# A change to a kernel

A Trainium2 kernel in Tile. Each change is traced through the code before it is run; then its result is given, and at the end why.

## The inputs

From the reference program:

~~~python
D_MODEL = 1024
BATCH = 1
SEQ = 1024
DEPTH = 1
CHUNK = 64
Q_BLOCK = 128
POOL_WINDOWS = (2, 4, 8, 16)
N_POOL_GROUPS = len(POOL_WINDOWS)
POOL_GROUP_DIM = D_MODEL // 8
POOL_DIM = N_POOL_GROUPS * POOL_GROUP_DIM
N_HEADS = 8
HEAD_DIM = D_MODEL // 16
V_HEAD_DIM = 2 * HEAD_DIM
QK_DIM = N_HEADS * 2 * HEAD_DIM
V_DIM = N_HEADS * V_HEAD_DIM
IN_DIM = POOL_DIM + 2 * QK_DIM + V_DIM
D_FF = 4 * D_MODEL
N_BRANCHES = 2
EPS = 1e-6
kernel_name = "hybrid_pool_diffattn_gated_encoder"
_drawn_inputs = setup_inputs
def setup_inputs(seed: int = 0) -> dict:
    key = jax.random.key(seed)
    ks = jax.random.split(key, 20)
    f32 = jnp.float32
    def nrm(k, shape, fan_in):
        return jax.random.normal(k, shape, f32) * (fan_in ** -0.5)
    def gain(k, shape):
        return 1.0 + 0.05 * jax.random.normal(k, shape, f32)
    return {
        "x": jax.random.normal(ks[0], (BATCH, SEQ, D_MODEL), f32),
        "g_mix": gain(ks[1], (DEPTH, D_MODEL)),
        "w_in": nrm(ks[2], (DEPTH, D_MODEL, IN_DIM), D_MODEL),
        "w_pool_grp": nrm(ks[3], (DEPTH, N_POOL_GROUPS, POOL_GROUP_DIM, POOL_GROUP_DIM), POOL_GROUP_DIM),
        "pool_scale": gain(ks[4], (DEPTH, POOL_DIM)),
        "g_q": gain(ks[5], (DEPTH, HEAD_DIM)),
        "g_k": gain(ks[6], (DEPTH, HEAD_DIM)),
        "lambda_qk": 0.1 * jax.random.normal(ks[7], (DEPTH, 4, HEAD_DIM), f32),
        "g_sub": gain(ks[8], (DEPTH, V_HEAD_DIM)),
        "w_branch_pool": nrm(ks[9], (DEPTH, POOL_DIM, D_MODEL), POOL_DIM),
        "w_branch_attn": nrm(ks[10], (DEPTH, V_DIM, D_MODEL), V_DIM),
        "w_gate": nrm(ks[11], (DEPTH, D_MODEL, N_BRANCHES * D_MODEL), D_MODEL),
        "b_gate": 0.01 * jax.random.normal(ks[12], (DEPTH, N_BRANCHES * D_MODEL), f32),
        "w_out": nrm(ks[13], (DEPTH, D_MODEL, D_MODEL), D_MODEL),
        "g_ffn": gain(ks[14], (DEPTH, D_MODEL)),
        "w_up": nrm(ks[15], (DEPTH, D_MODEL, D_FF), D_MODEL),
        "w_down": nrm(ks[16], (DEPTH, D_FF, D_MODEL), D_FF),
    }
def setup_inputs(seed=0):
    import zlib
    import numpy as np
    out = dict(_drawn_inputs(seed))
    spreads = {}
    factors = {'pool_scale': 2.671, 'g_q': 2.828, 'g_k': 2.782, 'g_sub': 2.739, 'b_gate': 8.0}
    for name, (base, spread) in spreads.items():
        noise = np.random.default_rng([zlib.crc32(name.encode()), seed]).standard_normal(out[name].shape)
        drawn = base * np.exp(spread * noise) if base else spread * noise
        out[name] = __import__('jax').numpy.asarray(drawn.astype(out[name].dtype))
    for name, factor in factors.items():
        out[name] = (out[name] * factor).astype(out[name].dtype)
    return out
~~~

## The kernel

This version passes the check below. Parts that the changes do not touch are left out, as marked.

~~~python
from contextlib import ExitStack, contextmanager
import concourse.bass as bass
import concourse.tile as tile
from concourse import mybir
from concourse.masks import make_identity
from concourse._compat import with_exitstack
F32 = mybir.dt.float32
F32R = mybir.dt.float32r
I32 = mybir.dt.int32
AF = mybir.ActivationFunctionType
ALU = mybir.AluOpType
AX = mybir.AxisListType
PSUM = bass.MemoryType.PSUM
DRAM = bass.MemoryType.DRAM
P = 128
S = 1024
D = 1024
NT = S // P
NK = D // P
H = 8
HD = 64
POOLD = 512
WINDOWS = (2, 4, 8, 16)
EPS = 1e-6
MASKED = 1.0e30
BIG = 3.0e38
LAMBDA_INIT = 0.2
N_U, N_W, N_RAW, N_V = 11, 8, 2, 6
N_FW, N_FR, N_FO = 4, 2, 2
N_Q, N_QN = 3, 2
N_Z, N_S, N_T, N_F = 2, 2, 2, 1
N_YU = 5
N_QKVW = 8 * H
N_AHEAD_B, N_AHEAD_A = 5, 3
PREP_AT = (2, 4, 6, 8)
START = "x0 g x1 w0 w1 w2u w3u n0 s0p s1 x2 s2p s3 x3 p"
NX = [-2, -1, 0, 0, 0, 1, 2, 3]
LX = [-2, -2, -2, -2, 0, 0, 1, 1]
FU = 170
LO = "DPPDDPDP"
N_SC = 8
N_GP = 2
G_ROW, N_WARM, N_WARM2 = 96, 4, 1
FIRST_ACT = (
    "sq0 sq1 w0h T00h w1h T02h w2h T01h w3h T03h w4h T10h w5h T12h w6h T11h w7h T13h "
    "sq2 gc sq3 sq4 zq00 V00h T20h T22h T21h T23h lx zq01 V01h di T30h T32h gate00h gate01h"
)
FIRST_DVE = (
    "hn00 hn01 rs1 w0l T00l hn10 T02l hn11 T01l w3l T03l w4l T10l T12l w6l T11l T13l rs2 hn20 hn21 rs3 "
    "zr00 gg V00l qn00 T20l T22l hn30 hn31 T21l T23l rs4 lp ls nl zr01 V01l hn40 hn41 T30l T32l"
)
FIRST_PE = "z000"
G_DIST, G_COLS = 1, 2
O = "B1 C2 H6 D3 R7 E4 F5 W-2 A0"
ORDER = [(w[0], int(w[1:])) for w in O.split()]
G_FIRST, G_Z = 9, 10
LATE = 700
N_OP, N_E1, N_E2, N_R1, N_R2 = 8, 11, 6, 4, 3
@with_exitstack
def encoder_kernel(
    ctx: ExitStack,
    tc: tile.TileContext,
    x: bass.AP,
    g_mix: bass.AP,
    w_in: bass.AP,
    w_pool_grp: bass.AP,
    pool_scale: bass.AP,
    g_q: bass.AP,
    g_k: bass.AP,
    lambda_qk: bass.AP,
    g_sub: bass.AP,
    w_branch_pool: bass.AP,
    w_branch_attn: bass.AP,
    w_gate: bass.AP,
    b_gate: bass.AP,
    w_out: bass.AP,
    g_ffn: bass.AP,
    w_up: bass.AP,
    w_down: bass.AP,
    out: bass.AP,
):
    nc = tc.nc
    x, out = x[0], out[0]
    w_in, w_gate, w_out = w_in[0], w_gate[0], w_out[0]
    w_branch_pool, w_branch_attn = w_branch_pool[0], w_branch_attn[0]
    w_up, w_down, w_pool_grp = w_up[0], w_down[0], w_pool_grp[0]
    const = ctx.enter_context(tc.tile_pool(name="const", bufs=1))
    units = ctx.enter_context(tc.tile_pool(name="units", bufs=1))
    dram = ctx.enter_context(tc.tile_pool(name="dram", bufs=1, space=DRAM))
    mix = ctx.enter_context(ExitStack())
    hp0 = [mix.enter_context(tc.tile_pool(name=f"hp0{i}", bufs=4)) for i in "ab"]
    hp1 = [mix.enter_context(tc.tile_pool(name=f"hp1{i}", bufs=4)) for i in "ab"]
    wpool = mix.enter_context(tc.tile_pool(name="wpool", bufs=1))
    rpool = mix.enter_context(tc.tile_pool(name="rpool", bufs=N_RAW))
    fp = mix.enter_context(tc.tile_pool(name="fp", bufs=1))
    attn = mix.enter_context(ExitStack())
    fq = attn.enter_context(tc.tile_pool(name="fq", bufs=1))
    up = attn.enter_context(tc.tile_pool(name="up", bufs=N_U))
    ps_z = mix.enter_context(tc.tile_pool(name="ps_z", bufs=N_Z, space=PSUM))
    ps_f = mix.enter_context(tc.tile_pool(name="ps_f", bufs=N_F, space=PSUM))
    hcount = [0, 0]
    def htile(shape, dt, name, th):
        hcount[th] += 1
        return (hp1 if th else hp0)[(hcount[th] - 1) // 4 % 2].tile(shape, dt, tag="H", name=name)
    def ut(shape, dt, name):
        return up.tile(shape, dt, tag="U", name=name)
    def raw(shape, name):
        return rpool.tile(shape, F32, tag="raw", name=name)
    def f(ap):
        return ap.bitcast(F32)
    marks = {}
    def split(hi, lo, src, lo_eng=None, key=None):
        a = nc.scalar.copy(hi, src)
        b = (lo_eng or nc.vector).tensor_tensor(lo, src, f(hi), op=ALU.subtract)
        if key:
            marks[key + "h"], marks[key + "l"] = a.ins, b.ins
        return b
    def queue_behind(ins, first):
        tc.add_manual_dep(
            ins, first.name,
            mybir.DependencyInfo(mybir.DependencyClass.NoSync, mybir.DependencyReason.DATA),
            reason="issue order",
        )
    def in_turn(keys):
        keys = keys.split()
        for a, b in zip(keys, keys[1:]):
            queue_behind(marks[b], marks[a])
    def mm3(ps, lhs_hi, lhs_lo, rhs_hi, rhs_lo, first, last, more=False):
        kw = {"skip_group_check": True} if more else {}
        nc.tensor.matmul(ps, lhs_hi, rhs_hi, start=first, stop=False, **kw)
        nc.tensor.matmul(ps, lhs_hi, rhs_lo, start=False, stop=False, **kw)
        return nc.tensor.matmul(ps, lhs_lo, rhs_hi, start=False, stop=last, **kw).ins
    def wt(shape, name):
        return wpool.tile(shape, F32R, tag="W", name=name, bufs=N_W)
    def fw_tile(shape, name):
        return wpool.tile(shape, F32R, tag="fw", name=name, bufs=N_FW)
    def fo_tile(name):
        return fp.tile([P, 576], F32, tag="fo", name=name, bufs=N_FO)
    def fr_tile(shape, name):
        return fp.tile(shape, F32, tag="fr", name=name, bufs=N_FR)
    def fu_tile(name):
        return fq.tile([P, S], F32, tag="fu", name=name)
    def load_cols2(src, c0, name, tile_fn):
        rw = raw([P, 4, 2 * P], f"r{name}")
        nc.sync.dma_start(rw, src[0 : 4 * P, c0 : c0 + 2 * P].rearrange("(kk p) c -> p kk c", p=P))
        ws = []
        for j in range(2):
            w = tile_fn([P, 2, 4, P], f"w{name}_{j}")
            split(w[:, 0], w[:, 1], rw[:, :, j * P : (j + 1) * P], nc.gpsimd)
            ws.append([w])
        return ws
    def load_rows(src, r0, c0, name, tile_fn):
        rw = raw([P, 2, 512], f"r{name}")
        nc.sync.dma_start(rw, src[r0 : r0 + 2 * P, c0 : c0 + 512].rearrange("(kk p) c -> p kk c", p=P))
        ws = []
        for j in range(2):
            w = tile_fn([P, 2, 512], f"w{name}_{j}")
            split(w[:, 0], w[:, 1], rw[:, j, :])
            ws.append(w)
        return ws
    def proj_T(ps, ws, rhs, th, nk=NK):
        for k in range(nk):
            w = ws[k // 4]
            r_hi, r_lo = rhs(k, th)
            mm3(ps, w[:, 0, k % 4, :], w[:, 1, k % 4, :], r_hi, r_lo, k == 0, k == nk - 1)
        return ps
    def split_halves(rw, name, tile_fn):
        ts = []
        for th in range(2):
            t = tile_fn([P, 2, 512], F32R, f"{name}_{th}", th)
            split(t[:, 0, :], t[:, 1, :], rw[:, th * 512 : (th + 1) * 512])
            ts.append(t)
        return ts
    def load_split(src, r0, name, tile_fn):
        rw = raw([P, S], f"r{name}")
        loaded[name] = nc.sync.dma_start(rw, src[r0 : r0 + P, :]).ins
        return split_halves(rw, name, tile_fn)
    def y_scaled(d, rbs):
        rw = wpool.tile([P, S], F32, tag="W", name=f"ry{d}", bufs=N_W)
        nc.sync.dma_start(rw, y_dram[d * P : (d + 1) * P, :])
        n = S // len(rbs)
        for i, rb in enumerate(rbs):
            js = slice(i * n, (i + 1) * n)
            nc.sync.dma_start(rb, r_dram[d][js].partition_broadcast(P))
            nc.vector.scalar_tensor_tensor(rw[:, js], rw[:, js], gs, rb, op0=ALU.mult, op1=ALU.mult)
        return rw
    def pair(t):
        return t[:, 0, :], t[:, 1, :]
    def branch_pool(d, ws, ps_fn):
        gs_ = [gate_half(d, th) for th in range(2)]
        for th in range(2):
            ps = proj_T(ps_fn(f"bp{d}_{th}"), ws, lambda k, th: pair(ypT[k][th]), th, nk=4)
            nc.vector.tensor_tensor(mp[d, th], ps, gs_[th], op=ALU.mult)
    ones = units.tile([P, P], F32R, name="ones")
    nc.gpsimd.memset(f(ones), 1.0)
    identf = units.tile([P, P], F32, name="identf")
    make_identity(nc, identf)
    mhalf = const.tile([P, NT], F32, name="mhalf")
    nc.gpsimd.memset(mhalf, -0.5)
    inv = const.tile([P, 16], F32, name="inv")
    for i in range(16):
        nc.gpsimd.memset(inv[:, i : i + 1], 1.0 / (i + 1))
    cols = const.tile([P, 24], F32, name="cols")
    gs = const.tile([P, 1], F32, name="gs")
    zero = const.tile([P, 1], F32, name="zero")
    y_dram = dram.tile([D, S], F32, name="y_dram")
    r_dram = dram.tile([H, S], F32, name="r_dram")
    p_dram = dram.tile([POOLD, S], F32, name="p_dram")
    g_dram = dram.tile([2 * D, S], F32, name="g_dram")
    yd = dram.tile([S, D], F32, name="yd")
    def rsq(dst, ss, n, c):
        first = nc.vector.tensor_scalar(dst, ss, c, EPS, op0=ALU.mult, op1=ALU.add).ins
        nc.gpsimd.tensor_tensor(dst, dst, mhalf[:, :n], op=ALU.pow)
        return first
    def norm_transpose(xt, gb, t, dst, hn, small, banks, halves=False):
        th, c0 = t // 4, (t % 4) * P
        ss = small.tile([P, 1], F32, tag="ss", name=f"ss{t}", bufs=2)
        rs = small.tile([P, 1], F32, tag="rs", name=f"rs{t}", bufs=2)
        if halves:
            s1 = small.tile([P, 1], F32, tag="ss1", name=f"ss1{t}")
            marks[f"sq{t}"] = nc.scalar.activation(hn[:, 0:512], xt[:, 0:512], AF.Square, accum_out=ss).ins
            nc.vector.tensor_tensor_reduce(
                out=hn[:, 512:D], in0=xt[:, 512:D], in1=xt[:, 512:D],
                scale=1.0, scalar=D * EPS, op0=ALU.mult, op1=ALU.add, accum_out=s1,
            )
            nc.vector.tensor_scalar(rs, s1, ss, 1.0 / D, op0=ALU.add, op1=ALU.mult)
            nc.gpsimd.tensor_tensor(rs, rs, mhalf[:, 0:1], op=ALU.pow)
        else:
            marks[f"sq{t}"] = nc.scalar.activation(hn, xt, AF.Square, accum_out=ss).ins
            marks[f"rs{t}"] = rsq(rs, ss, 1, 1.0 / D)
        for j in range(2):
            js = slice(j * 512, (j + 1) * 512)
            marks[f"hn{t}{j}"] = nc.vector.scalar_tensor_tensor(
                hn[:, js], xt[:, js], rs, gb[j], op0=ALU.mult, op1=ALU.mult
            ).ins
            trp, trtag = banks[j % len(banks)]
            ps = trp.tile([P, 512], F32, tag=trtag, name=f"hps{t}_{j}")
            for i in range(4):
                k = 4 * j + i
                marks[f"tr{t}{k}"] = nc.tensor.transpose(
                    ps[:, i * P : (i + 1) * P], hn[:, k * P : (k + 1) * P], identf
                ).ins
            for i in range(2):
                kp = 2 * j + i
                src = ps[:, i * 256 : (i + 1) * 256].rearrange("p (a b) -> p a b", a=2)
                split(
                    dst[kp, th, 0][:, :, c0 : c0 + P], dst[kp, th, 1][:, :, c0 : c0 + P], src, key=f"T{t}{kp}"
                )
    def alloc_T(tile_fn, prefix, th):
        return {
            (kp, th, hl): tile_fn([P, 2, 512], F32R, f"{prefix}{kp}_{th}_{hl}", th)
            for kp in range(NK // 2)
            for hl in range(2)
        }
    with ExitStack() as ph:
        sq_pool = ph.enter_context(tc.tile_pool(name="sq", bufs=1))
        sp = ph.enter_context(tc.tile_pool(name="sp", bufs=1))
        ps_s = ph.enter_context(tc.tile_pool(name="ps_s", bufs=N_S, space=PSUM))
        ps_o = ph.enter_context(tc.tile_pool(name="ps_o", bufs=1, space=PSUM))
        ps_t = ph.enter_context(tc.tile_pool(name="ps_t", bufs=N_T, space=PSUM))
        def s1(shape, dt, name, tag, bufs=1):
            return sq_pool.tile(shape, dt, tag=tag, name=name, bufs=bufs)
        xs, x_loads = {}, []
        def utf(shape, name):
            return ut(shape, F32, name)
        def kv_tiles(h):
            K = [ut([P, 2, 512], F32R, f"K{h}_{i}") for i in range(2)]
            V = [ut([P, 4, 2, P], F32R, f"V{h}_{i}") for i in range(2)]
            KV[h] = (K, V)
        def load_x(t):
            xs[t] = ut([P, D], F32, f"x{t}")
            for c in range(0, D, 512 if t == 0 else D):
                e = c + 512 if t == 0 else D
                x_loads.append(nc.sync.dma_start(xs[t][:, c:e], x[t * P : (t + 1) * P, c:e]).ins)
        w_qkv = w_in[:, POOLD:].rearrange("(kk p) (s c) -> p kk s c", p=P, s=3)
        Wh = {}
        raws = {}
        def load_w(h, kp, raw_fn=raw):
            rw = raw_fn([P, 2, 384], f"rqkv{h}_{kp}")
            for i in range(2):
                marks[f"lw{h}{2 * kp + i}"] = nc.sync.dma_start(
                    rw[:, i, :].rearrange("p (s c) -> p s c", s=3),
                    w_qkv[:, 2 * kp + i, :, h * P : (h + 1) * P],
                ).ins
            raws[h, kp] = rw
        def norm_x(t):
            if t % 4 == 0:
                hT.update(alloc_T(htile, "hT", t // 4))
            if FU >> t & 1:
                hn = fu_tile(f"hn{t}")
            else:
                hn = ut([P, D], F32, f"hn{t}")
            banks = [(ps_t, "tr"), (ps_s, "sc")][: 2 if t < N_SC else 1]
            gb = g_ps if t < N_GP else [g_ps[0], gmb]
            norm_transpose(xs.pop(t), gb, t, hT, hn, sp, banks, t == 0)
        def split_w(h, kp, eng):
            rw = raws.pop((h, kp))
            for i in range(2):
                w = wt([P, 2, 384], f"wqkv{h}_{2 * kp + i}")
                if not h:
                    eng = nc.gpsimd if LO[2 * kp + i] == "P" else nc.vector
                split(w[:, 0, :], w[:, 1, :], rw[:, i, :], eng, "" if h else f"w{2 * kp + i}")
                Wh.setdefault(h, []).append(w)
        KV = {}
        hT = {}
        for w in START.split():
            if w[0] == "x":
                load_x(int(w[1]))
            elif w[0] == "n":
                norm_x(int(w[1]))
            elif w[0] == "w":
                load_w(0, int(w[1]), utf if w[2:] else raw)
            elif w[0] == "s":
                split_w(0, int(w[1]), nc.gpsimd if w[2:] else nc.vector)
            elif w[0] == "p":
                gqk = sp.tile([P, 2, HD], F32, name="gqk")
                with tc.issue_after(x_loads[-1]):
                    nc.sync.dma_start(gqk[:, 0, :], g_q[0].partition_broadcast(P))
                with tc.issue_after(x_loads[-1]):
                    nc.sync.dma_start(gqk[:, 1, :], g_k[0].partition_broadcast(P))
                lqk = s1([P, 4, HD], F32, "lqk", "oq")
                with tc.issue_after(x_loads[-1]):
                    nc.sync.dma_start(lqk, lambda_qk[0].partition_broadcast(P))
            elif w[0] == "g":
                gmb = sp.tile([P, 512], F32, name="gmb")
                g_row = fu_tile("g_row")
                nc.scalar.dma_start(g_row[G_ROW : G_ROW + 1, :], g_mix)
                nc.vector.memset(g_row[0:G_ROW, :], 0.0)
                warm = ps_s.tile([P, 512], F32, tag="sc", name="warm")
                for _ in range(N_WARM):
                    nc.tensor.matmul(warm[:, 0:P], f(ones), f(ones), start=True, stop=True)
                banks = (ps_o, "o"), (ps_f, "f")
                g_ps = [pool.tile([P, 512], F32, tag=tag, name=f"g_ps{tag}") for pool, tag in banks]
                for j, ps in enumerate(g_ps):
                    k = slice(0, G_ROW + 1)
                    nc.tensor.matmul(ps, f(ones)[k, :], g_row[k, j * 512 : (j + 1) * 512], start=True, stop=True)
                for _ in range(N_WARM2):
                    nc.tensor.matmul(warm[:, 0:P], f(ones), f(ones), start=True, stop=True)
        rows = sp.tile([32, P], F32, name="rows")
        nc.gpsimd.memset(rows, 0.0)
        with tc.issue_after(x_loads[-1]):
            nc.sync.dma_start(rows[0:16, :], b_gate[0].rearrange("(r p) -> r p", p=P))
            nc.sync.dma_start(rows[16:20, :], pool_scale[0].rearrange("(r p) -> r p", p=P))
            nc.sync.dma_start(rows[20:21, :], g_sub)
        dist = s1([P, S], F32, "dist", "dist")
        def distances():
            di = ut([P, S], I32, "di")
            nc.gpsimd.iota(di, pattern=[[-1, S]], base=S - P, channel_multiplier=1)
            marks["di"] = nc.scalar.activation(dist, di, AF.Abs).ins
            nc.gpsimd.memset(dist[0:64, S - 64 : S], MASKED)
        def columns():
            cols_ps = ps_t.tile([P, 512], F32, tag="tr", name="cols_ps")
            nc.tensor.transpose(cols_ps[:, 0:32], rows, identf[0:32, 0:32])
            nc.vector.tensor_copy(cols, cols_ps[:, 0:24])
            nc.vector.tensor_scalar(gs, cols[:, 20:21], 1.0 - LAMBDA_INIT, None, op0=ALU.mult)
        def small_params():
            marks["gg"] = nc.vector.scalar_tensor_tensor(
                gg, gqk[:, 0, :], HD ** -0.5, gqk[:, 1, :], op0=ALU.mult, op1=ALU.mult
            ).ins
            marks["lp"] = nc.vector.tensor_tensor(lp, lqk[:, 0:4:2, :], lqk[:, 1:4:2, :], op=ALU.mult).ins
            marks["ls"] = nc.vector.tensor_reduce(ls, lp, axis=AX.X, op=ALU.add).ins
            marks["lx"] = nc.scalar.activation(ls, ls, AF.Exp).ins
            marks["nl"] = nc.vector.scalar_tensor_tensor(
                nlam, ls[:, 1:2], -LAMBDA_INIT, ls[:, 0:1], op0=ALU.add, op1=ALU.subtract
            ).ins
        sq = sp.tile([P, 4, HD + 1], F32, name="sq")
        nc.gpsimd.memset(sq[:, :, HD : HD + 1], EPS)
        gg = sp.tile([P, HD], F32, name="gg")
        lp = sp.tile([P, 2, HD], F32, name="lp")
        ls = sp.tile([P, 2], F32, name="ls")
        nlam = sp.tile([P, 1], F32, name="nlam")
        st = {}
        ATs = {}
        Zs = {}
        SS = {}
        gghs = {}
        def head_start(h):
            gghs[h] = sp.tile([P, HD], F32, tag="ggh", name=f"ggh{h}", bufs=2)
            nc.gpsimd.tensor_scalar(gghs[h], gg, -(2.0 ** (h + 1)), None, op0=ALU.mult)
            kv_tiles(h)
            Zs[h] = sp.tile([P, 2, NT], F32, tag="Z", name=f"Z{h}", bufs=2)
            SS[h] = sp.tile([P, NT], F32, tag="SS", name=f"SS{h}", bufs=2)
        def stage_qkv(h, t):
            th, c0 = t // 4, (t % 4) * P
            z = ps_z.tile([P, 512], F32, tag="z", name=f"z{h}_{t}")
            st[h, t] = {"z": z}
            for k in range(NK):
                l_hi = hT[k // 2, th, 0][:, k % 2, c0 : c0 + P]
                l_lo = hT[k // 2, th, 1][:, k % 2, c0 : c0 + P]
                w = Wh[h][k]
                marks[f"z{h}{t}{k}"] = mm3(z[:, 0:384], l_hi, l_lo, w[:, 0, :], w[:, 1, :], k == 0, k == NK - 1)
                yield
        def stage_prep(h, t):
            th = t // 4
            V, ggh = KV[h][1], gghs[h]
            z = st[h, t]["z"]
            ms = sp.tile([P, 4], F32, tag="ms", name=f"ms{h}_{t}", bufs=3)
            key = f"{h}{t}"
            marks["zq" + key] = nc.scalar.activation(
                sq[:, :, 0:HD], z[:, 0:256].rearrange("p (a b) -> p a b", a=4), AF.Square, scale=HD ** -0.5
            ).ins
            marks["zr" + key] = nc.vector.tensor_reduce(ms, sq, axis=AX.X, op=ALU.add).ins
            nc.gpsimd.tensor_tensor(ms, ms, mhalf[:, 0:4], op=ALU.pow)
            split(V[th][:, t % 4, 0, :], V[th][:, t % 4, 1, :], z[:, 256:384], key="V" + key)
            qn = s1([P, 2, 2, HD], F32, f"qn{h}_{t}", "qn", N_QN)
            marks["qn" + key] = nc.vector.tensor_tensor(
                qn.rearrange("p m a b -> p a m b"),
                z[:, 0:256].rearrange("p (a m b) -> p a m b", a=2, m=2),
                ms.rearrange("p (a m) -> p a m", a=2).unsqueeze(3).broadcast_to([P, 2, 2, HD]),
                op=ALU.mult,
            ).ins
            nc.gpsimd.tensor_tensor(
                qn[:, :, 1, :], qn[:, :, 1, :], ggh.unsqueeze(1).broadcast_to([P, 2, HD]), op=ALU.mult
            )
            st[h, t] = {"qn": qn}
            yield
        def stage_qkT(h, t):
            th, c0 = t // 4, (t % 4) * P
            K, qn = KV[h][0][th], st[h, t]["qn"]
            tr = ps_t.tile([P, 512], F32, tag="tr", name=f"tk{h}_{t}")
            for m in range(2):
                nc.tensor.transpose(
                    tr[:, m * P : (m + 1) * P], qn[:, m, :, :].rearrange("p a b -> p (a b)"), identf
                )
            Q = s1([P, 2, 2, P], F32R, f"Q{h}_{t}", "Q", N_Q)
            both = tr[:, 0 : 2 * P].rearrange("p (m c) -> p m c", m=2)
            q, k = slice(0, HD), slice(HD, P)
            nc.scalar.copy(Q[:, 0], both)
            nc.vector.tensor_tensor(Q[:, 1], both, f(Q[:, 0]), op=ALU.subtract)
            Kt = f(K[:, :, c0 : c0 + P])
            nc.sync.dma_start(Kt[k], f(Q[k, 0]))
            nc.sync.dma_start(Kt[q], f(Q[k, 1]))
            nc.sync.dma_start(f(Q[k]), f(Q[q]))
            st[h, t]["Q"] = Q
            yield
        def stage_scores(h, t):
            K, Q = KV[h][0], st[h, t]["Q"]
            n = (t + 1) * P
            if t < 4:
                sb = ut([P, 2, 512], F32, f"s{h}_{t}")
                s = [sb[:, 0, :], sb[:, 1, :]]
            else:
                s = [ut([P, S], F32, f"s{h}_{t}_{i}") for i in range(2)]
            nm = sp.tile([P, 2, 2], F32, tag="nm", name=f"nm{h}_{t}", bufs=3)
            Z = Zs[h]
            o0 = S - P - P * t
            for i in range(2):
                last = None
                for c in range(0, n, 512):
                    w = min(512, n - c)
                    sc = ps_s.tile([P, 512], F32, tag="sc", name=f"sc{h}_{t}_{i}_{c}")
                    rhs = K[c // 512][:, i, 0:w]
                    dst = sc[:, 0:w]
                    if w == P:
                        rhs = rhs.unsqueeze(1).broadcast_to([P, 2, P])
                        dst = sc[:, 0 : 2 * P].rearrange("p (a b) -> p a b", a=2)
                    nc.tensor.matmul(dst, Q[:, 1, i, :], rhs, start=True, stop=False)
                    nc.tensor.matmul(dst, Q[:, 0, i, :], rhs, start=False, stop=True)
                    acc = nm[:, i, c // 512 : c // 512 + 1]
                    nc.vector.tensor_tensor_reduce(
                        out=s[i][:, c : c + w], in0=sc[:, 0:w], in1=dist[:, o0 + c : o0 + c + w],
                        scale=2.0 ** -(h + 1), scalar=BIG if last is None else last,
                        op0=ALU.add, op1=ALU.min, accum_out=acc,
                    )
                    last = acc
                    if c + 512 < n:
                        yield
                nc.scalar.activation(
                    s[i][:, 0:n], s[i][:, 0:n], AF.Exp, bias=last, scale=-1.0, accum_out=Z[:, i, t : t + 1]
                )
                if i == 0:
                    yield
            cf = sp.tile([P, 1], F32, tag="cf", name=f"cf{h}_{t}", bufs=3)
            nc.vector.reciprocal(cf, Z[:, 1, t : t + 1])
            nc.vector.scalar_tensor_tensor(cf, cf, Z[:, 0, t : t + 1], nlam, op0=ALU.mult, op1=ALU.mult)
            nc.vector.scalar_tensor_tensor(
                s[0][:, 0:n], s[1][:, 0:n], cf, s[0][:, 0:n], op0=ALU.mult, op1=ALU.add
            )
            if (h, t) == (H - 1, NT - 1):
                nc.vector.tensor_scalar(zero, Z[:, 1, t : t + 1], 0.0, None, op0=ALU.mult)
            st[h, t]["a"] = s[0]
            yield
        def new_AT(h, p):
            ATs[h, p] = [ut([P, 2, 2, 256], F32R, f"AT{h}_{p}_{j}") for j in range(p + 1)]
        def stage_aT(h, t):
            p, qc = t // 2, (t % 2) * P
            if t % 2 == 0:
                new_AT(h, p)
            rooms = ATs[h, p]
            a = st[h, t]["a"]
            for j in range((t + 4) // 4):
                nb = min(4, t + 1 - 4 * j)
                ta = ps_t.tile([P, 512], F32, tag="tr", name=f"ta{h}_{t}_{j}")
                for i in range(nb):
                    nc.tensor.transpose(
                        ta[:, i * P : (i + 1) * P], a[:, (4 * j + i) * P : (4 * j + i + 1) * P], identf
                    )
                src = ta[:, 0 : nb * P].rearrange("p (a b) -> p a b", a=nb)
                for i in range(0, nb, 2):
                    n = min(2, nb - i)
                    hi, lo = (rooms[2 * j + i // 2][:, d, 0:n, qc : qc + P] for d in range(2))
                    split(hi, lo, src[:, i : i + n, :])
                if j == (t + 4) // 4 - 1:
                    del st[h, t]
                yield
        def stage_pv(h, p):
            V, rooms = KV[h][1], ATs.pop((h, p))
            po = ps_o.tile([P, 512], F32, tag="o", name=f"po{h}_{p}")
            both = po.rearrange("p (d c) -> p d c", d=2)
            nkt = 2 * p + 2
            order = [*range(nkt - 2), nkt - 1, nkt - 2] if p else [0, 1]
            for i, kt in enumerate(order):
                v_hi, v_lo = (V[kt // 4][:, kt % 4, d, :] for d in range(2))
                a = rooms[kt // 2][:, :, kt % 2, :]
                if kt < nkt - 1:
                    nc.tensor.matmul(both, v_hi, a, start=i == 0, stop=False)
                    nc.tensor.matmul(po[:, 0:256], v_lo, a[:, 0, :], start=False, stop=i == nkt - 1)
                else:
                    for v in (v_hi, v_lo):
                        nc.tensor.matmul(both[:, :, P:256], v, a[:, :, P:256], start=False, stop=i == nkt - 1 and v is v_lo)
                if i % 2 and i < nkt - 1:
                    yield
            oS = s1([P, 256], F32, f"oS{h}_{p}", "oS", 2)
            oq = s1([P, 256], F32, f"oq{h}_{p}", "oq")
            nc.scalar.copy(oS, po[:, 256:512])
            nc.vector.tensor_tensor(oS, po[:, 0:256], oS, op=ALU.add)
            nc.scalar.activation(oq, oS, AF.Square)
            nc.scalar.dma_start(y_dram[h * P : (h + 1) * P, p * 256 : (p + 1) * 256], oS)
            oqs = s1([P, 2, 256], F32R, f"oqs{h}_{p}", "oqs")
            split(oqs[:, 0, :], oqs[:, 1, :], oq)
            st[h, p, "o"] = (po, oq, oqs)
            yield
        def stage_ssq(h, p):
            po, oq, oqs = st.pop((h, p, "o"))
            nc.tensor.matmul(po[:, 256:512], ones, oqs[:, 0, :], start=True, stop=False)
            nc.tensor.matmul(po[:, 256:512], ones, oqs[:, 1, :], start=False, stop=True)
            for i in range(2):
                nc.vector.tensor_tensor_reduce(
                    out=oq[:, i * P : (i + 1) * P], in0=po[:, 256 + i * P : 256 + (i + 1) * P], in1=identf,
                    scale=1.0, scalar=0.0, op0=ALU.mult, op1=ALU.add,
                    accum_out=SS[h][:, 2 * p + i : 2 * p + i + 1],
                )
            yield
        def stage_norm(h):
            rz = sp.tile([P, NT], F32, tag="rz", name=f"rz{h}")
            r = sp.tile([P, NT], F32, tag="r", name=f"r{h}")
            nc.vector.reciprocal(rz, Zs[h][:, 0, :])
            nc.vector.tensor_tensor(r, SS[h], rz, op=ALU.mult)
            nc.vector.tensor_tensor(r, r, rz, op=ALU.mult)
            nc.vector.tensor_scalar(r, r, 1.0 / P, EPS, op0=ALU.mult, op1=ALU.add)
            nc.gpsimd.tensor_tensor(r, r, mhalf, op=ALU.pow)
            nc.gpsimd.tensor_tensor(r, r, rz, op=ALU.mult)
            tr = ps_t.tile([P, 512], F32, tag="tr", name=f"trr{h}")
            nc.tensor.transpose(tr[0:NT, 0:P], r, identf)
            rT = sp.tile([NT, P], F32, tag="rT", name=f"rT{h}")
            nc.scalar.copy(rT, tr[0:NT, 0:P])
            nc.scalar.dma_start(r_dram[h].rearrange("(t q) -> t q", q=P), rT)
            yield
        first_loads = list(x_loads)
        small_params()
        N = H * NT
        def stage(w, g):
            h, t = divmod(g, NT)
            if w == "A":
                if t == 0:
                    head_start(h)
                yield from stage_qkv(h, t)
            elif w == "B":
                yield from stage_prep(h, t)
            elif w == "C":
                yield from stage_qkT(h, t)
            elif w == "D":
                yield from stage_scores(h, t)
            elif w == "E":
                yield from stage_aT(h, t)
            elif w == "F" and t % 2:
                yield from stage_pv(h, t // 2)
            elif w == "H" and t % 2:
                yield from stage_ssq(h, t // 2)
            elif w == "R" and t == NT - 1:
                yield from stage_norm(h)
            elif w == "W" and t == 0 and h:
                for kp in range(NK // 2):
                    load_w(h, kp)
                    split_w(h, kp, nc.gpsimd)
        for g in range(-2, N + 8):
# ... lines 587 to 589 left out
            for t in range(1, NT):
                if NX[t] == g:
                    norm_x(t)
                    if t == 1:
                        marks["gc"] = nc.scalar.copy(gmb, g_ps[1]).ins
            if g == G_DIST:
                distances()
# ... lines 597 to 612 left out
    def fill_w(src, c0, name):
        ws = []
        for j in range(2):
            rw = fr_tile([P, 4, P], f"fr{name}_{j}")
            nc.sync.dma_start(
                rw, src[j * 512 : (j + 1) * 512, c0 : c0 + P].rearrange("(kk p) c -> p kk c", p=P)
            )
            w = fw_tile([P, 2, 4, P], f"fw{name}_{j}")
            stored["lo"] = split(w[:, 0], w[:, 1], rw, nc.gpsimd, f"{name}{j}").ins
            ws.append(w)
        return ws
    nb = [0]
    def spare_bank(name):
        nb[0] += 1
        pool, tag = (ps_f, "f") if nb[0] % 3 == 0 else (ps_z, "z")
        return pool.tile([P, 512], F32, tag=tag, name=name)
    def fill_bank(name):
        return ps_f.tile([P, 512], F32, tag="f", name=name)
    def fill_proj(ws, th, name, bank_fn=fill_bank):
        ps = bank_fn(name)
        for k in range(NK):
            w = ws[k // 4]
            mm3(
                ps, w[:, 0, k % 4, :], w[:, 1, k % 4, :],
                hT[k // 2, th, 0][:, k % 2, :], hT[k // 2, th, 1][:, k % 2, :], k == 0, k == NK - 1,
            )
        return ps
    def pool_group(g):
        win = WINDOWS[g]
        ws = fill_w(w_in, g * P, f"pool{g}")
        rg = fr_tile([P, P], f"rgrp{g}")
        nc.sync.dma_start(rg, w_pool_grp[g])
        wg = fq.tile([P, 2, P], F32R, tag="wg", name=f"wgrp{g}")
        split(wg[:, 0, :], wg[:, 1, :], rg, nc.gpsimd)
        u = fu_tile(f"u{g}")
        for th in range(2):
# ... lines 649 to 669 left out
            m = fq.tile([P, 2, 512], F32R, tag="mx", name=f"mix{g}_{th}")
            split(m[:, 0, :], m[:, 1, :], cur[:, n0:n])
            yield
            ps = ps_f.tile([P, 512], F32, tag="f", name=f"yp{g}_{th}")
# ... lines 674 to 677 left out
    def gate_cols(c):
        ws = fill_w(w_gate, c * P, f"gate{c}")
        for th in range(2):
            ps = fill_proj(ws, th, f"g{c}_{th}", spare_bank if c >= G_Z else fill_bank)
            fo = fo_tile(f"go{c}_{th}")
            nc.scalar.activation(fo[:, 0:512], ps, AF.Identity, bias=cols[:, c : c + 1])
            nc.scalar.dma_start(g_dram[c * P : (c + 1) * P, th * 512 : (th + 1) * 512], fo[:, 0:512])
            yield
    def gates():
        for c in range(2 * NK - 2):
            yield from gate_cols(c)
        for gen in [gate_cols(c) for c in (2 * NK - 2, 2 * NK - 1)] * 2:
            next(gen)
            yield
    stored = {}
    loaded = {}
    wa_dram = dram.tile([28, P, 2, 512], F32, name="wa_dram")
    ORDER_BA = [(j, kk) for j in "1267543" for kk in range(4)]
    def weight_unit(src, digits, kk, ch):
        cs = slice(ch * 256, (ch + 1) * 256)
        q = fq.tile([P, 4, 256], F32, tag="mx", name=f"wq{kk}_{ch}")
# ... lines 699 to 705 left out
        def put(j, a):
            d = buf[:, nput[0] % 2]
            nput[0] += 1
            nc.gpsimd.tensor_copy(d[:, 0, :].bitcast(F32R), a)
            nc.gpsimd.tensor_tensor(d[:, 1, :].bitcast(F32R), a, d[:, 0, :], op=ALU.subtract)
            nc.sync.dma_start(digits[ORDER_BA.index((j, kk))][:, :, cs], d)
        def minus(o, x_, y_):
            nc.gpsimd.tensor_tensor(o, x_, y_, op=ALU.subtract)
# ... lines 714 to 728 left out
    def gate_step():
        more = next(gate_units, "end") != "end"
        steps[0] += 1
        if steps[0] in PREP_AT:
            prepare_weights()
        return more
    def prepare_weights():
        with tc.issue_after(stored["lo"]):
            weight_unit(w_branch_attn, wa_dram, *units_left.pop(0))
    with tc.issue_after(first_loads[-1]):
        with tc.issue_after(marks["T22h"]):
            gate_step()
        for _ in range(G_FIRST - 1):
            gate_step()
    for g in range(4):
        for _ in pool_group(g):
# ... lines 745 to 747 left out
    assert not units_left
    for keys in (FIRST_ACT, FIRST_DVE, FIRST_PE):
        in_turn(keys)
    vpool = attn.enter_context(tc.tile_pool(name="vpool", bufs=1))
    pb = mix.enter_context(tc.tile_pool(name="pb", bufs=5, space=PSUM))
    nbank = [0, 0]
    def bank(name):
        nbank[0] += 1
        i = nbank[0] % 8
        if 1 <= i <= 3:
            return (ps_f if i == 3 else ps_z).tile([P, 512], F32, tag="f" if i == 3 else "z", name=name)
        return pb.tile([P, 512], F32, tag="b", name=name)
    def ypt_tile(shape, dt, name, th):
        return htile(shape, dt, name, 0)
    def tmp(name):
        nbank[1] += 1
        return fr_tile([P, 512], name) if nbank[1] % 4 in (1, 2) else fo_tile(name)[:, 0:512]
    def gate_half(r0, th):
        gt = tmp(f"g{r0}_{th}")
        loaded[f"g{r0}_{th}"] = nc.sync.dma_start(
            gt, g_dram[r0 * P : (r0 + 1) * P, th * 512 : (th + 1) * 512]
        ).ins
        nc.scalar.activation(gt, gt, AF.Sigmoid, bias=zero)
        return gt
    def row_factors(d):
        return [fq.tile([P, S], F32, tag=("fu", "mx")[d % 2], name=f"rb{d}")]
# ... lines 774 to 778 left out
    def ys_of(kk):
        return [yr[kk + j][:, i * 512 : (i + 1) * 512] for i, j in ((0, 0), (0, 4), (1, 0), (1, 4))]
    def first_sums(kk):
        b11, b21, b12, b22 = ys_of(kk)
        nc.vector.tensor_tensor(b12, b22, b12, op=ALU.subtract)
        nc.vector.tensor_tensor(sums[kk], b12, b11, op=ALU.add)
    def second_sums(kk):
        b11, b21, b12, b22 = ys_of(kk)
        nc.vector.tensor_tensor(b11, b22, sums[kk], op=ALU.subtract)
        nc.vector.tensor_tensor(b21, b21, sums[kk], op=ALU.subtract)
    def slabs(tiles):
        return [t[:, i, :] for t in tiles for i in range(2)]
    def up_slab(name):
        return ut([P, 2, 512], F32, name)
    def h_slab(name):
        return hp0[1].tile([P, 2, 512], F32, tag="H", name=name)
# ... lines 795 to 798 left out
    def load_wr(k):
        wr[k] = ut([P, S], F32, f"wr{k}")
        nc.sync.dma_start(wr[k], w_branch_attn[k * P : (k + 1) * P, :])
    def ws_of(kk):
        return [wr[kk + j][:, i * 512 : (i + 1) * 512] for i, j in ((0, 0), (0, 4), (1, 0), (1, 4))]
    def first_weight_sums(kk):
        a11, a12, a21, a22 = ws_of(kk)
        nc.vector.tensor_tensor(a21, a11, a21, op=ALU.subtract)
        nc.vector.tensor_tensor(s2s[kk], a22, a21, op=ALU.subtract)
    def second_weight_sums(kk):
        a11, a12, a21, a22 = ws_of(kk)
        nc.vector.tensor_tensor(a11, s2s[kk], a11, op=ALU.add)
        nc.vector.tensor_tensor(a12, a12, s2s[kk], op=ALU.subtract)
    def load_a(n):
        j, kk = ORDER_BA[n]
        wa_ba[n] = wa = first_a[n] if n < 4 else (ut if n > 23 else fw_tile_)([P, 2, 512], F32R, f"wa{n}")
        if kk < 2:
            with tc.issue_after(loaded["g7_1" if n > 3 else "g5_0"]):
                nc.sync.dma_start(f(wa), wa_dram[n])
            return
        a11, a12, a21, a22 = ws_of(kk)
        a = {"1": a11, "2": a12, "6": s2s[kk], "5": a11, "7": a21, "4": a22, "3": a12}[j]
        split(wa[:, 0, :], wa[:, 1, :], a)
        if j == "2":
            second_weight_sums(kk)
    def fw_tile_(shape, dt, name):
        return fw_tile(shape, name)
    def split_b(n):
        j, kk = ORDER_BA[n]
        b11, b21, b12, b22 = ys_of(kk)
        b = {"1": b11, "2": b21, "6": sums.get(kk), "5": b11, "7": b12, "4": b21, "3": b22}[j]
        yb_ba[n] = yb = vpool.tile([P, 2, 512], F32R, tag="B", name=f"yb{n}", bufs=6)
        split(yb[:, 0, :], yb[:, 1, :], b)
        if j == "2":
            first_sums(kk)
            second_sums(kk)
    def ba_step(banks, n):
        j, kk = ORDER_BA[n]
        wa, yb = wa_ba.pop(n), yb_ba.pop(n)
        acc = j in "6543"
        for dd in range(4):
            c = slice(dd * P, (dd + 1) * P)
            mm3(
                banks[dd], wa[:, 0, c], wa[:, 1, c], yb[:, 0, :], yb[:, 1, :],
                not acc and kk == 0, kk == 3, acc,
            )
    def gated(d, th, c, src=None):
        nc.vector.tensor_tensor(c, src or c, gate_half(NK + d, th), op=ALU.mult)
        nc.vector.tensor_tensor(c, c, mp[d, th], op=ALU.add)
    def merged(d, th, c):
        mT[d, th] = t = (hp1[1 - d // 4] if th else hp0[d // 4]).tile([P, 2, 512], F32R, tag="H", name=f"mT{d}_{th}")
        split(t[:, 0, :], t[:, 1, :], c)
    for i, (a_, th) in enumerate(((0, 0), (2, 0), (4, 1), (6, 1), (4, 0), (6, 0), (0, 1), (2, 1))):
        t = hp1[i // 4].tile([P, 2, 512], F32, tag="H", name=f"mp{a_}_{th}")
# ... lines 853 to 873 left out
    def copies(name, banks, tiles):
        kept_ba[name] = slabs(tiles)
        for c, ps in zip(kept_ba[name], banks):
            nc.scalar.copy(c, ps)
    def plus(name, banks):
        for c, ps in zip(kept_ba[name], banks):
            nc.vector.tensor_tensor(c, ps, c, op=ALU.add)
        return list(enumerate(kept_ba[name]))
# ... lines 882 to 913 left out
    def pool_of(stack, name, bufs, space=None, side=None):
        kw = {} if space is None else {"space": space}
        return stack.enter_context(
            tc.tile_pool(name=name, bufs=bufs, reuse_waits="tile", side=side, **kw)
        )
    def add(eng, out_, a, b):
        eng.tensor_tensor(out_, a, b, op=ALU.add)
    def sub(eng, out_, a, b):
        eng.tensor_tensor(out_, a, b, op=ALU.subtract)
    dve, pool = nc.vector, nc.gpsimd
    hs = ctx.enter_context(ExitStack())
    norms = ExitStack()
    edge = ctx.enter_context(tc.tile_pool(name="edge", bufs=1, side="right"))
    nc.gpsimd.memset(edge.tile([P, 120], F32, name="edge"), 0.0)
# ... lines 928 to 930 left out
    py = pool_of(norms, "py", 4, side="right")
    nt = pool_of(norms, "nt", 1, side="right")
    Bq = {
        q: tuple(nb_pool.tile([P, 4, 512], F32R, tag="h", name=f"B{q}{i}") for i in "hl")
        for q in ("11", "21")
    }
    gfb = nt.tile([P, D], F32, name="gfb")
# ... lines 938 to 940 left out
    def out_proj(ws, t, dh):
        th, c0 = t // 4, (t % 4) * P
        cs = slice(dh * 512, (dh + 1) * 512)
        if t not in y:
            y[t] = py.tile([P, D], F32, tag="y", name=f"y{t}")
        nc.sync.dma_start(y[t][:, cs], x[t * P : (t + 1) * P, cs])
        if th:
            ps = pb.tile([P, 512], F32, tag="b", name=f"op{t}_{dh}")
# ... lines 949 to 958 left out
    def w_room(shape, name):
        return wpool.tile(shape, F32R, tag="W", name=name, bufs=N_W)
    def h_room(shape, name):
        return hp0[1].tile(shape, F32R, tag="H", name=name)
    def w_out_half(dh, tag, rooms):
        ws = {}
        for d in (4, 6, 0, 2) if tag else (0, 2, 4, 6):
            ws[d], ws[d + 1] = load_rows(w_out, d * P, dh * 512, f"o{tag}{dh}_{d}", rooms[d // 4])
        return ws
    def b_split(q, c0, src, eng):
        hi, lo = Bq[q]
        split(hi[:, :, c0 : c0 + P], lo[:, :, c0 : c0 + P], src, eng)
    last = {}
    def norm_token(t, bank_fn):
        ss = const.tile([P, 2], F32, tag="nss", name=f"nss{t}", bufs=2)
        rs = const.tile([P, 1], F32, tag="nrs", name=f"nrs{t}", bufs=2)
# ... lines 975 to 997 left out
    nd = dram.tile([2, 4, P, 4, P], F32, name="nd")
    def first_half(t):
        b11, b21 = norm_token(t, lambda j, name: bank(name))
        b_split("11", t * P, b11, dve)
        b_split("21", t * P, b21, dve)
        r11, d21 = (tmp(f"{n}_{t}").rearrange("p (a b) -> p a b", a=4) for n in ("r11", "d21"))
        nc.scalar.copy(r11, b11)
        sub(dve, d21, b21, r11)
        nc.sync.dma_start(nd[0, t], r11)
        nc.sync.dma_start(nd[1, t], d21)
# ... lines 1008 to 1033 left out
    def ev(name, shape=(P, 512)):
        return e1.tile(list(shape), F32, tag="ev", name=name)
    for q in ("T2", "T1", "T3", "22", "T4"):
        Bq[q] = tuple(hpT[q].tile([P, 4, 512], F32R, tag="h", name=f"B{q}{i}") for i in "hl")
    kept_b = {}
    T1s = {}
    def second_half(t, between=None):
# ... lines 1041 to 1044 left out
        b12, b22 = norm_token(t, lambda j, name: bm.tile([P, 512], F32, tag="ZWY"[j], name=name))
# ... lines 1046 to 1076 left out
    NP = w_up.shape[1] // 256
    U_NAMES = ("11", "12", "22", "S1", "S2", "S3", "S4")
    ud = {
        (n, q): dram.tile([P, 2, 512], F32, name=f"ud{n}_{q}") for n in U_NAMES for q in range(NP // 2)
    }
    SIDES = {
# ... lines 1083 to 1085 left out
    ADDS = "673"
    def u_product(ps, j, a):
        hi, lo = Bq[SIDES[j][1]]
        for k in range(4):
            mm3(
                ps, a[:, 0, k, :], a[:, 1, k, :], hi[:, k, :], lo[:, k, :],
                j not in ADDS and k == 0, k == 3, j in ADDS,
            )
    def a_op(p, name, src, eng):
        a = (pw1 if name == "11" else pw).tile([P, 2, 4, P], F32R, tag="op", name=f"A{name}_{p}")
        last[f"A{name}_{p}"] = split(a[:, 0], a[:, 1], src, eng).ins
        return a
    def up_pair(p):
        cols_p = w_up[:, p * 2 * P : (p + 1) * 2 * P].rearrange("(kk p) (i c) -> i p kk c", p=P, i=2)
        def load(i, pool_):
            r = pool_.tile([P, NK, P], F32, tag="rw", name=f"wu{p}_{i}")
            nc.sync.dma_start(r, cols_p[i])
            return {f"{i + 1}{j + 1}": r[:, 4 * j : 4 * j + 4, :] for j in range(2)}
        A = load(0, pr1)
        X = bx.tile([P, 512], F32, tag="X", name=f"X{p}", bufs=4)
        Y = (bm if p % 2 else bx).tile([P, 512], F32, tag="Y", name=f"Y{p}")
# ... lines 1107 to 1110 left out
        C = {}
        def finish(q, ps, part):
            r = ev(f"u{q}_{p}")
            last[f"u{q}_{p}"] = dve.tensor_tensor(r, ps, part, op=ALU.add).ins
            nc.scalar.activation(r, r, AF.Relu)
            nc.scalar.activation(r, r, AF.Square)
            C[q] = r
        def store(name, src, queue=nc.sync):
            queue.dma_start(ud[name, p // 2][:, p % 2, :], src)
# ... lines 1120 to 1124 left out
        S1, S2, S3, S4 = (
            (e2 if p % 3 or i > 2 else es).tile([P, 4, P], F32, tag="sm", name=f"s{i}_{p}")
# ... lines 1127 to 1134 left out
        Z = zp.tile([P, 512], F32, tag=zt, name=f"Z{p}", bufs=zb)
# ... lines 1136 to 1145 left out
        W = bm.tile([P, 512], F32, tag="W", name=f"W{p}")
# ... lines 1147 to 1170 left out
    AHEAD = 4
    body = [now, now]
    def first_pairs():
        here, tc.cur_priority = tc.cur_priority, now
        next(pairs[0])
        next(pairs[0])
        body[0] = tc.cur_priority
        tc.cur_priority += 40
        next(pairs[1])
        body[1] = tc.cur_priority
        tc.cur_priority = here
        return last["x1"], last["u11_1"]
# ... lines 1183 to 1200 left out
    for _ in pairs[0]:
# ... lines 1202 to 1211 left out
        for _ in pairs[p]:
# ... lines 1213 to 1225 left out
    NQ = NP // 2
    T1s, T2s = {}, {}
    def kept(tag, q):
        return pd.tile([P, 2, 512], F32, tag=tag, name=f"{tag}_{q}", bufs=NQ)
    def keep(name):
        return pd.tile([P, 512], F32, tag="kp", name=name, bufs=12)
    def quarter(j, q, ab, dh):
        nraw[1] += j not in "1t"
        first = q % 4 < 2 if j == "1" else j != "t" and nraw[1] % 3 == 0
        r = prws[0 if first else 1].tile([P, 2, 512], F32, tag="rw", name=f"wd{j}_{q}_{ab}{dh}")
        nc.sync.dma_start(r, wd[ab, :, q, :, dh * 512 : (dh + 1) * 512])
        return r
# ... lines 1238 to 1260 left out
    def t1_made(q):
        b12 = quarter("t", q, 0, 1)
        T1s[q] = kept("T1", q)
        sub(dve, T1s[q], b12, b11.pop(q))
    def operands(j, q):
        nraw[0] += 1
        ur = purs[nraw[0] > 2 and nraw[0] % 2].tile([P, 2, 512], F32, tag="ur", name=f"ur{j}_{q}")
        nc.sync.dma_start(ur, ud[SIDES[j][0], q])
        out_ = []
        for n, src, pool_ in (("u", ur, puo), ("w", second(j, q), pwo)):
            hi, lo = (pool_.tile([P, 2, 512], F32R, tag="op", name=f"{n}{j}_{q}{x}") for x in "hl")
            split(hi, lo, src, dve)
            out_ += [hi, lo]
        return out_
    ends = NQ - 1, NQ - 3
    def d_step(banks, j, q, ops, ts):
        uh, ul, wh, wl = ops
        for i in range(2):
            for t in ts:
                c = slice(t * P, (t + 1) * P)
                mm3(
                    banks[t], uh[:, i, c], ul[:, i, c], wh[:, i, :], wl[:, i, :],
                    j not in ADDS and q == 0 and i == 0, q == ends[(j, t) == ("4", 3)] and i == 1, j in ADDS,
                )
    def operands_behind(j, q):
        if (j, q) != ("1", 3):
            return operands(j, q)
        with tc.issue_after(last[f"u12_{NP - 1}"]):
            return operands(j, q)
    def last_step(ps, j, q, ops, half):
        uh, ul, wh, wl = ops
        c, cs = slice(3 * P, 4 * P), slice(half * 256, half * 256 + 256)
        for i in range(2):
            mm3(
                ps, uh[:, i, c], ul[:, i, c], wh[:, i, cs], wl[:, i, cs],
                half == 1 and q == NQ - 2 and i == 0, q == NQ - 1 and i == 1, half == 0,
            )
# ... lines 1298 to 1313 left out
    def residual(name, t, dh):
        r = pd.tile([P, 512], F32, tag="yr", name=f"{name}{t}{dh}", bufs=3)
        nc.sync.dma_start(r, yd[t * P : (t + 1) * P, dh * 512 : (dh + 1) * 512])
        return r
    def with_residual(banks, name, th, dh):
        got = []
        for t in range(4):
            k = keep(f"{name}{t}")
            add(dve, k, banks[t], residual(name, 4 * th + t, dh))
            got.append(k)
        return got
    def finish_out(banks, parts, th, dh, rest=None):
        for t in range(4):
            add(dve, parts[t], banks[t], parts[t])
            r0 = (4 * th + t) * P
            c0 = dh * 512
            if rest is None or t < 3:
                nc.sync.dma_start(out[r0 : r0 + P, c0 : c0 + 512], parts[t])
                continue
            nc.sync.dma_start(out[r0 : r0 + P, c0 : c0 + 256], parts[t][:, 0:256])
            add(dve, parts[t][:, 256:512], rest[:, 256:512], parts[t][:, 256:512])
            nc.sync.dma_start(out[r0 : r0 + P, c0 + 256 : c0 + 512], parts[t][:, 256:512])
    def four(tag):
        return [bd.tile([P, 512], F32, tag=tag, name=f"D{tag}{t}", bufs=4) for t in range(4)]
# ... lines 1338 to 1345 left out
    DX = four("a")
    d_product(DX, "1", early=early)
    x1 = with_residual(DX, "x1y", 0, 0)
    DY = four("b")
# ... lines 1350 to 1353 left out
    DZ = four("b")
# ... lines 1355 to 1361 left out
    DV = four("a")
    rest = bd.tile([P, 512], F32, tag="b", name="Drest", bufs=4)
    d_product(DV, "4", rest)
    finish_out(DV, U3, 1, 0, rest)
_INS = [
# ... lines 1367 to 1369 left out
_OUTS = [((1, 1024, 1024), "float32")]
def kernel(**inputs):
# ... lines 1372 to 1378 left out
    for name in _INS:
        a = _np.ascontiguousarray(inputs[name])
        arrays[f"in_{name}_dram"] = a
        args.append(nc.dram_tensor(f"in_{name}_dram", a.shape, _mybir.dt.from_np(a.dtype), kind="ExternalInput").ap())
    for i, (shape, dtype) in enumerate(_OUTS):
        dt = _mybir.dt.from_np(_np.dtype(dtype))
        args.append(nc.dram_tensor(f"out_{i}_dram", shape, dt, kind="ExternalOutput").ap())
# ... lines 1386 to 1391 left out
~~~

## The check

Each version is built for the chip and then run in the instruction-level simulator with its race detector on. The run must end, and the outputs must be finite and agree with the reference within bounds. A version can fail by a data race, a semaphore race, a deadlock, NaN or inf, wrong values, a read of memory that it has not written, or a refusal by the build. The simulator fills memory that was never written with NaN and refuses most reads of bytes that still belong to an earlier tile. Tile gives a tile its slot at its first write; tiles of one tag take their slots in the order in which the code first writes them, while other ready work may be reordered; a deadlock over slots is found when the kernel is built.

## Change 1, to the kernel above

~~~diff
--- before.py
+++ after.py
@@ -43,13 +43,13 @@
 G_ROW, N_WARM, N_WARM2 = 96, 4, 1
 FIRST_ACT = (
     "sq0 sq1 w0h T00h w1h T02h w2h T01h w3h T03h w4h T10h w5h T12h w6h T11h w7h T13h "
-    "sq2 gc sq3 sq4 zq00 V00h T20h T22h T21h T23h lx zq01 V01h di T30h T32h gate00h gate01h"
+    "sq2 gc sq3 zq00 V00h T20h T22h sq4 T21h T23h zq01 V01h T30h T32h lx di gate00h gate01h"
 )
 FIRST_DVE = (
     "hn00 hn01 rs1 w0l T00l hn10 T02l hn11 T01l w3l T03l w4l T10l T12l w6l T11l T13l rs2 hn20 hn21 rs3 "
-    "zr00 gg V00l qn00 T20l T22l hn30 hn31 T21l T23l rs4 lp ls nl zr01 V01l hn40 hn41 T30l T32l"
+    "zr00 gg T20l V00l T22l hn30 T21l hn31 T23l qn00 rs4 zr01 V01l hn40 T30l hn41 T32l lp ls nl"
 )
-FIRST_PE = "z000"
+FIRST_PE = "z000 z001 tr13 z002 z003 tr17 z004 z010 z005 z011 z006 z012 z007 z013 z014 tr23 z015 z016 tr27 z017 z021 tr33 z023 tr37 z024"
 G_DIST, G_COLS = 1, 2
 O = "B1 C2 H6 D3 R7 E4 F5 W-2 A0"
 ORDER = [(w[0], int(w[1:])) for w in O.split()]
@@ -382,7 +382,8 @@
             SS[h] = sp.tile([P, NT], F32, tag="SS", name=f"SS{h}", bufs=2)
         def stage_qkv(h, t):
             th, c0 = t // 4, (t % 4) * P
-            z = ps_z.tile([P, 512], F32, tag="z", name=f"z{h}_{t}")
+            pool, tag = (ps_f, "f") if (h, t) == (0, 2) else (ps_z, "z")
+            z = pool.tile([P, 512], F32, tag=tag, name=f"z{h}_{t}")
             st[h, t] = {"z": z}
             for k in range(NK):
                 l_hi = hT[k // 2, th, 0][:, k % 2, c0 : c0 + P]
~~~

### Trace

1. The diff by hunk.
 - `FIRST_ACT`: `sq4` moves from before `zq00 V00h` to after `T22h`; `lx` and `di` move to after `T32h`.
 - `FIRST_DVE`: `T20l`, `V00l`, `qn00`, the `hn3x`/`T2xl` pairs and `lp ls nl` are reordered.
 - `FIRST_PE`: grows from one key to 25, mixing `z0tk` and `trtk`.
 - `stage_qkv`: `z0_2` moves from `ps_z`/"z" (2 banks) to `ps_f`/"f" (1 bank). Shape stays [128, 512] F32, one 2 KiB bank.

2. Do all new PE keys exist? `marks[f"tr{t}{k}"]` gives tr13, tr17, tr23, tr27, tr33, tr37. `marks[f"z{h}{t}{k}"]` gives z000 to z007, z010 to z017, z021, z023, z024. Each is three digits with h=0, so none collides. The names close.

3. Does `z0_2` overwrite something live in the "f" bank? The earlier tenant is `g_ps[1]`, read by hn01 and hn11 (`gb = g_ps if t < N_GP`) and by `gc`. hn11 precedes T01l on DVE, and gc precedes sq3 on ACT. Neither needs a t=2 product, so the bank frees. The next tenant in the visible code is a gate fill, written later in the code. The readers of `z0_2` are its stage B lines, which come through `st[h, t]["z"]`. No collision, since Tile orders tenants of a slot.

4. Does interleaving z00k with z01k break accumulation? `z0_0` and `z0_1` are separate "z" banks. The Trainium skill's PSUM page says that a first matmul clears bits only in its own 2 KiB bank. The sums survive.

5. Is there a cycle in the PE list, first trips? z001 needs T00 and w1. tr13 needs hn10, which follows T00l. z003 needs T01 and w3, both placed before anything that needs tr17 (T12h follows w5h). z010 needs T10, after w4. z005 needs w5h, after T10h. z006 needs w6, after T12, which needs tr17, already behind. z012 needs T11, after w6. z007 needs w7h, after T11h. All point backwards.

6. Middle and end of that list. tr23 needs hn20, which needs rs2 and sq2, all after T13. tr27 needs hn21 and so `gc`. Bank hps0_1 is released by T02 and T03. z021 needs T20; tr33 needs hn30, after T22l. T22 needs tr27, which is earlier. z023 needs T21, then hn31, tr37; z024 needs T22. No loop.

7. DVE and the parameter tail: zr00 needs zq00, which needs z007, which nothing after rs3 feeds. `ls` now follows T32l, `lx` follows T32h, `nl` follows `lx`. hn40 needs rs4 and sq4, and ACT reaches sq4 after T22h. By data alone these close too.

8. Which first writes does the ACT list now swap? `sq4` is `nc.scalar.activation(hn, xt, AF.Square, ...)`, the first write of `hn4`. `FU >> t & 1` with FU = 170 = 0b10101010 is 0 for t = 4, so `hn = ut([P, D], F32, f"hn{t}")`: tag "U". `NX[4]` is 0, so that write is traced at g = 0.

9. `V00h` is the copy into `V[th][:, 0, 0, :]` for h=0, t=0, the first write of `V0_0`. `kv_tiles` makes it with `ut(...)`, tag "U" as well. Stage B has offset 1, so it is traced at g = 1, after `norm_x(4)`. In tag "U" the code order of first writes is hn4, then V0_0, and slots go in that order.

10. Does the new order agree? `in_turn` chains zq00, V00h, T20h, T22h, sq4, so sq4 must be scheduled after V00h. The tag requires V0_0 to take its slot after hn4 has, which happens at sq4. V00h waits for sq4 and sq4 waits for V00h. Could free capacity rescue it? The constraint is the order of first writes, not the number of slots, so 11 buffers do not help. Before the change sq4 stood ahead of V00h, in agreement.

11. Is `di` a similar case? Its first write is `nc.gpsimd.iota`, on another queue; the key marks only the Abs that reads it. Moving that key does not reverse a first write. hn3 uses tag "fu", and sq3 stays ahead. Only hn4 conflicts.

12. Weighing: the bank move, accumulations and PE list hold. The inversion between hn4 and V0_0 in tag "U" is fixed by unconditional edges and would be met while scheduling, before any simulation. The forecast is a deadlock over slots found at build.

Verdict before the run: it deadlocks (chance of passing: 12 in 100).

### Result

The version deadlocked.

~~~text
DeadlockException: Deadlock detected!
Tile frgate1_0_6607 (needed by I-6608, InstDMACopy from kernel.py::618) is waiting for a slot of tag 'fr' of pool 'fp' (bufs=2); all of that tag's slots are held by frgate0_0_6512, frgate0_1_6517.
Tile wq0_1_6673 (needed by I-6674, InstDMACopy from kernel.py::702) is waiting for a slot of tag 'mx' of pool 'fq' (bufs=1); all of that tag's slots are held by wq0_0_6578.
Tile rqkv1_2_833 (needed by I-834, InstDMACopy from kernel.py::281) is waiting for a slot of tag 'raw' of pool 'rpool' (bufs=2); all of that tag's slots are held by rqkv1_0_815, rqkv1_1_824.
Tile wqkv1_0_818 (needed by I-819, InstTensorCopy from kernel.py::113) is waiting for a slot of tag 'W' of pool 'wpool' (bufs=8); all of that tag's slots are held by wqkv0_0_212, wqkv0_1_215, wqkv0_2_218, wqkv0_3_221, wqkv0_4_226, wqkv0_5_229, wqkv0_6_232, wqkv0_7_235.
Tile ggh2_1767 (needed by I-1768, InstTensorScalarPtr from kernel.py::379) is waiting for a slot of tag 'ggh' of pool 'sp' (bufs=2); all of that tag's slots are held by ggh0_379, ggh1_1008.
If the tiles on a line above must be live at the same time, raise bufs= for their tag or give some of them another tag.
  line 1387, in kernel: with _tile.TileContext(nc, schedule_with_timeline_sim=True) as tc:
~~~

## Trying a fix

Step 10 found it. Its `V00h`/`sq4` cycle stops ACT, so `gate00h` cannot release `frgate0_0_6512`, and unfinished head 0 holds `wqkv0_0_212` to `wqkv0_7_235`; the lines printed are downstream. A repair must put `sq4` before `V00h`; behind `zq00` keeps the most of the change.

~~~diff
--- before.py
+++ after.py
@@ -44,5 +44,5 @@
 FIRST_ACT = (
     "sq0 sq1 w0h T00h w1h T02h w2h T01h w3h T03h w4h T10h w5h T12h w6h T11h w7h T13h "
-    "sq2 gc sq3 zq00 V00h T20h T22h sq4 T21h T23h zq01 V01h T30h T32h lx di gate00h gate01h"
+    "sq2 gc sq3 zq00 sq4 V00h T20h T22h T21h T23h zq01 V01h T30h T32h lx di gate00h gate01h"
 )
 FIRST_DVE = (
~~~

`hn4` now takes its "U" slot at `sq4`, before `V00h` first writes `V0_0`, as in the code. `zq00` writes only `sq`, so it may stay ahead. The other new keys point backwards across ACT, DVE and PE, and `z0_2` follows `g_ps[1]` in "f". The remaining risk is `di` holding its slot until after `T32h`, or a left-out line that adds a tenant; the released x, weight and `hn0` tiles should leave room. Chance of passing: 87 in 100.

The patched version passed the check.

The pass confirms that `sq4` before `V00h` ends the stall, and the patch cures the fault; the patched version was not run on a chip. It gives up the move of `sq4` behind `T22h`; `zq00` ahead of `sq4` stays. "A repair must put `sq4` before `V00h`" is too strong: a separate tag for `hn4`, given SBUF room, would also remove the tie, but was not tried.

## Why change 1 failed

The rule that decides the case is that tiles of one tag are first written in the order in which the code writes them; it is stated with the check. An issue list whose `in_turn` edges reverse two such writes therefore closes a cycle, whatever `bufs` is.

On a chip. The build stops while the instructions are being ordered, so no program exists and nothing reaches a chip.

The trace in hindsight. The forecast was right, and steps 8 to 10 decided it. The patched version moves exactly that key and passes, which settles the cause as far as a run can, although the message names no "U" tile.

The pass also settles, for the check, the doubts closed in steps 3 to 7 and 11: `z0_2` in the "f" bank, the PE order, the DVE tail and the moved `di` all remain in the patched version.

Step 3 is loose in "Neither needs a t=2 product": `gc` reads none, but it stands after `sq2`, a t = 2 activation, in `FIRST_ACT`. Its conclusion stands, since `sq2` needs nothing from `z0_2`.

To carry over. When an issue-order list such as `FIRST_ACT` is rearranged, find which keys are first writes of tiles in a shared tag, and check that neither the list, nor the lists and the data dependencies taken together, force two first writes of one tag against the order in which the code writes them.
